# A change to a kernel

A Trainium2 kernel in raw Bass. Each change is traced through the code before it is run; then its result is given, and at the end why.

## The inputs

From the reference program:

~~~python
D_MODEL = 1024
BATCH = 1
SEQ = 1024
DEPTH = 2
QBLOCK = 128
WINDOW = 128
EPS = 1e-6
ROPE_THETA = 10000.0
MLA_HEADS = D_MODEL // 128
MLA_Q_RANK = D_MODEL // 4
MLA_KV_RANK = D_MODEL // 8
MLA_NOPE = 64
MLA_ROPE = 32
MLA_V = 64
SWA_HEADS = D_MODEL // 128
SWA_KV_HEADS = SWA_HEADS // 4
SWA_HEAD_DIM = 64
FOX_HEADS = D_MODEL // 64
FOX_HEAD_DIM = 64
FOX_WIDTH = FOX_HEADS * FOX_HEAD_DIM
FORGET_BIAS_INIT = 2.0
EVEN_WIDTH = MLA_HEADS * MLA_V + SWA_HEADS * SWA_HEAD_DIM
EVEN_SPLITS = (MLA_Q_RANK, MLA_KV_RANK, MLA_ROPE, SWA_HEADS * SWA_HEAD_DIM,
               SWA_KV_HEADS * SWA_HEAD_DIM, SWA_KV_HEADS * SWA_HEAD_DIM, EVEN_WIDTH)
ODD_SPLITS = (FOX_WIDTH, FOX_WIDTH, FOX_WIDTH, FOX_HEADS, FOX_WIDTH)
N_EVEN = (DEPTH + 1) // 2
N_ODD = DEPTH // 2
DEPTH_2 = 1
MIX_WIDTH = D_MODEL
MLSTM_WIDTH = D_MODEL // 2
MLSTM_HEADS = 4
MLSTM_HEAD_DIM = MLSTM_WIDTH // MLSTM_HEADS
CHUNK = 64
CONV_WIDTH = 4
POOL_WIDTH = MIX_WIDTH - MLSTM_WIDTH
MEM_LEN = 256
def setup_inputs(seed=0):
    out = dict(first_inputs(seed))
    for name, value in second_inputs(seed + 1).items():
        if name != "x":
            out[name + "_2"] = value
    return out
def setup_inputs(seed=0):
    import zlib
    import numpy as np
    out = dict(_drawn_inputs(seed))
    spreads = {}
    factors = {'e_g_in': 3.056,
     'e_g_q_a': 8.0,
     'e_g_kv_a': 8.0,
     'e_sinks': 36.514,
     'b_i_2': 64.0,
     'head_norm_g_2': 4.912,
     'router_bias_2': 2.912,
     'ln_moe_b_2': 2.853,
     'o_g_in': 8.0,
     'o_b_f': 5.364,
     'pool_scale_2': 3.677}
    for name, (base, spread) in spreads.items():
        noise = np.random.default_rng([zlib.crc32(name.encode()), seed]).standard_normal(out[name].shape)
        drawn = base * np.exp(spread * noise) if base else spread * noise
        out[name] = __import__('jax').numpy.asarray(drawn.astype(out[name].dtype))
    for name, factor in factors.items():
        out[name] = (out[name] * factor).astype(out[name].dtype)
    return out
~~~

## The kernel

This version passes the check below. Parts that the changes do not touch are left out, as marked.

~~~python
from contextlib import ExitStack
import concourse.bass as bass
from concourse import mybir
F32 = mybir.dt.float32
BF16 = mybir.dt.bfloat16
I32 = mybir.dt.int32
U32 = mybir.dt.uint32
ALU = mybir.AluOpType
ACT = mybir.ActivationFunctionType
AXX = mybir.AxisListType.X
MUL, ADD, SUB, MAX, MIN = ALU.mult, ALU.add, ALU.subtract, ALU.max, ALU.min
S = 1024
D = 1024
NT = 8
NK = 8
EPS = 1e-6
LN_EPS = 1e-5
ALPHA = 2.0 ** 0.25
# ... lines 19 to 36 left out
C_TI = 896
# ... lines 38 to 42 left out
KW = 256
class Event:
    def __init__(self, sem, base=0):
        self.sem, self.base, self.n = sem, base, 0
    def block(self, n):
        at = self.n
        self.n += n
        return at
    def again(self, n=0):
        at = self.block(n)
        return Event(self.sem, self.base + at)
# ... lines 54 to 60 left out
    def wait_ge(self, event, value):
        if value > self.seen.get(id(event), 0):
            self.eng.wait_ge(event.sem, event.base + value)
            self.seen[id(event)] = value
class Chain:
    def __init__(self, eng, sem):
        self.eng, self.sem, self.n = eng, sem, 0
# ... lines 68 to 70 left out
    def done(self):
        self.eng.wait_ge(self.sem, self.n)
def program(nc, x, positions, e_g_in, e_w_in, e_g_q_a, e_w_q_up, e_g_kv_a, e_w_kv_up, e_sinks, e_w_out,
# ... lines 74 to 78 left out
    with ctx:
        def event(name):
            return Event(ctx.enter_context(nc.semaphore(name)))
        vec, act, pe, pool, sync = nc.vector, nc.scalar, nc.tensor, nc.gpsimd, nc.sync
        A = ctx.enter_context(nc.sbuf_tensor("arena", [128, 52920], F32))
# ... lines 84 to 86 left out
        IDX = ctx.enter_context(nc.sbuf_tensor("slots", [128, 32], I32))
        PUT = ctx.enter_context(nc.sbuf_tensor("places", [128, 32], I32))
# ... lines 89 to 96 left out
        x5 = nc.dram_tensor("x5_scratch", (S + 384, D), F32).ap()
# ... lines 98 to 104 left out
        HT = area(32 * KW).rearrange("p (k s) -> p k s", k=8)
        OT = area(32 * KW).rearrange("p (k s) -> p k s", k=8)
        WR = [area(16 * KW) for _ in range(4)]
        X0 = top[0]
        XB = [area(4 * KW) for _ in range(3)]
        SCR = area(60 * KW)
        CST = area(C_N)
# ... lines 112 to 114 left out
        def scr(kb, words):
            return SCR[:, int(kb * KW):int(kb * KW) + words]
        def bank(b, n=1):
            return PS[:, 512 * b:512 * (b + n)]
# ... lines 119 to 156 left out
        turns = (0, 2, 3, 1)
# ... lines 158 to 167 left out
        V = Waits(vec)
        C = Waits(act)
        P = Waits(pe)
        G = Waits(pool)
        Y = Waits(sync)
        vs = Chain(vec, c_v.sem)
        cs = Chain(act, c_a.sem)
        gs = Chain(pool, event("pool_step").sem)
        sq_done, eps_done, pow_done = event("squares_summed"), event("variance"), event("root")
        xn_done, x_turned = event("tile_normed"), event("tile_turned")
        ht_a, ht_v = event("turned_out_by_act"), event("turned_out_by_dve")
        proj_done, res_done = event("projected"), event("added")
        d_x = [event(f"x_landed_{i}") for i in range(3)]
        d_sx = [event(f"x_stored_{i}") for i in range(3)]
        d_sn = [event(f"normed_stored_{i}") for i in range(2)]
        d_c = event("constants_landed")
        d_pos = event("positions_landed")
        d_g = event("gains_landed")
# ... lines 186 to 193 left out
        def load(dst, src, event):
            sync.dma_start(dst, src, allow_slow_non_contiguous=True).then_inc(event.sem, 16)
# ... lines 196 to 198 left out
        def root(y, v):
            return pool.tensor_tensor(y, v, mhalf[:, 0:v.shape[1]], ALU.pow)
# ... lines 201 to 204 left out
        XN = [scr(52, 1024), scr(56, 1024)]
# ... lines 206 to 339 left out
        def act_entry_squares(t):
            C.wait_ge(d_x[t % 3], 16 * (t // 3 + 1))
            C.wait_ge(x_turned, 2 * t - 2)
            act.activation(XN[t % 2], XB[t % 3], ACT.Square, scale=1.0 / 32.0,
                           accum_out=ent[t % 3][:, 0:1]).then_inc(sq_done.sem, 1)
        def act_entry():
            act_entry_squares(0)
            act_entry_squares(1)
            for i in range(NT + 2):
                if i >= 2:
# ... lines 350 to 354 left out
                    act.activation(cn[:, 256:384], lb[:, 256:384], ACT.Square, scale=128.0 ** -0.5,
                                   accum_out=s[:, 1:2]).then_inc(lat_sq.sem, 1)
# ... lines 357 to 510 left out
        class Pairs:
# ... lines 512 to 544 left out
            def turned(self, eng, key):
# ... lines 546 to 740 left out
        def act_mla_exponentials(s):
            n, a8 = 128 * (s % 8 + 1), at8[s % 6]
            for h in range(2):
# ... lines 744 to 747 left out
                act.activation(mla.weights(s, h)[:, 0:n], bank(2 * h, 2)[:, 0:n], ACT.Exp, bias=a8[:, h:h + 1],
                               accum_out=a8[:, 2 + h:3 + h]).then_inc(ex_done.sem, 1)
# ... lines 750 to 902 left out
        def act_swa():
# ... lines 904 to 906 left out
            for s in range(32 + 3):
                if s < 32:
# ... lines 909 to 911 left out
                    for h in range(2):
                        act.activation(sw3[:, h, lo:256], sw3[:, h, lo:256], ACT.Exp, bias=a8[:, h:h + 1],
                                       accum_out=a8[:, 4 + h:5 + h])
# ... lines 915 to 994 left out
        class Step:
            def __init__(self, sq):
                self.eps, self.pow, self.xn = eps_done.block(NT), pow_done.block(NT), xn_done.block(NT)
                self.sq = sq_done.block(NT) if sq else None
                self.turn, self.a, self.v = x_turned.block(2 * NT), ht_a.block(NT), ht_v.block(NT)
                self.proj, self.res = proj_done.block(NT), res_done.block(NT)
# ... lines 1001 to 1017 left out
        def act_out_squares(st, i, stored):
# ... lines 1019 to 1022 left out
            act.activation(XN[i % 2], XB[i % 3], ACT.Square, scale=1.0 / 32.0,
                           accum_out=ent[i % 3][:, 0:1]).then_inc(sq_done.sem, 1)
# ... lines 1025 to 1057 left out
            def bank(self, p, i):
                return bank((7 * (p - self.first) + i) % 4)
# ... lines 1060 to 1092 left out
        def pe_out_pairs(st, names, before, more=None, ahead=None, late={}, begun=0, behind=None, turned=None):
# ... lines 1094 to 1132 left out
        def act_pairs_rms(st, before, stored, made=0, ahead=None):
# ... lines 1134 to 1150 left out
        def act_pairs_ln(st, before, xb, ahead=None, between=None, behind=None):
# ... lines 1152 to 1201 left out
        def dve_pairs_rms(st, names, before, xb, gains, made=0):
# ... lines 1203 to 1241 left out
        def pool_pairs(st, names, before, xb, root_of, last=None):
# ... lines 1243 to 1281 left out
        def pool_ln_root(st, i):
            s = lnst[i % 3]
            G.wait_ge(eps_done, st.eps + i + 1)
            root(s[:, 15:16], s[:, 14:15]).then_inc(pow_done.sem, 1)
# ... lines 1286 to 1296 left out
        def act_shares(i, dst, b, lo=0, hi=512):
            C.wait_ge(shares_made, i + 1)
            act.activation(dst[:, lo:hi], b[:, lo:hi], ACT.Copy).then_inc(shares_out.sem, 1)
# ... lines 1300 to 1306 left out
        def sp_out1():
# ... lines 1308 to 1311 left out
            for t in range(NT):
                Y.wait_ge(res_done, out1.res + t + 1)
                sync.dma_start(x1[128 * t:128 * t + 128, :], XB[t % 3]).then_inc(d_sx[t % 3].sem, 16)
                if t + 3 < NT:
                    Y.wait_ge(xn_done, out1.xn + t + 1)
# ... lines 1317 to 1335 left out
        NLK = tiled(XB[2][:, 0:128], 8)
# ... lines 1337 to 1467 left out
        def pe_fox_unit(unit, ks=range(8)):
# ... lines 1469 to 1476 left out
        def act_fox_unit(unit):
# ... lines 1478 to 1480 left out
            act.activation((QF, KF)[j][0][:, 512 * n:512 * n + 512], fox_bank(unit), ACT.Copy,
                           scale=(0.125, 1.0)[j]).then_inc(ring_a.sem, 1)
# ... lines 1483 to 1513 left out
        def act_quad_first(n):
# ... lines 1515 to 1518 left out
            act.activation(c11, bank(6 + 7 * n % 2), ACT.Copy, scale=f).then_inc(quad_a.sem, 1)
        def act_gate_tanh(q):
            for n in range(2):
                C.wait_ge(quad_v, 14 * q + (7, 5)[n])
                C.wait_ge(gates_done, 2 * q - 1 + n)
                act.activation(GX[n], OT[:, q, 512 * n:512 * n + 512], ACT.Tanh, scale=0.5).then_inc(tanh_done.sem, 1)
# ... lines 1525 to 1688 left out
        def act_fox_scores(u, blocks):
            p, g = u // 2, u % 2
            for b, h in blocks:
                if b < 4 * g:
# ... lines 1693 to 1695 left out
                    act.activation(sx(g, h, b, 0)[:, 0, :], fox_bank(("s", u, b, h)), ACT.Identity,
                                   bias=NLK[:, b, 2 * p + h:2 * p + h + 1]).then_inc(ring_a.sem, 1)
# ... lines 1698 to 1703 left out
        def act_fox():
# ... lines 1705 to 1709 left out
            act.activation(NLC[0:16, :], NLC[0:16, :], ACT.Ln, bias=1.0).then_inc(ff_exp.sem, 1)
# ... lines 1711 to 1713 left out
            for u in range(FOX_STEPS):
# ... lines 1715 to 1717 left out
                if u % 2:
                    C.wait_ge(vt_turned, u)
                    C.wait_ge(st_pv, u - 1)
                    act.activation(VF[:, 0:4, :], tiled(bank(4), 4), ACT.Copy).then_inc(vt_a.sem, 1)
                    C.wait_ge(vt_turned, u + 1)
                    act.activation(VF[:, 4:8, :], tiled(bank(5), 4), ACT.Copy).then_inc(vt_a.sem, 1)
# ... lines 1724 to 1803 left out
        def dve_fox():
# ... lines 1805 to 1825 left out
            vec.tensor_scalar(XB[2][:, 0:128], bank(5)[:, 0:128], -1.0, None, MUL).then_inc(lc_out.sem, 1)
# ... lines 1827 to 1893 left out
        def sp_out2():
# ... lines 1895 to 1897 left out
            for t in range(NT):
                Y.wait_ge(xn_done, out2.xn + t + 1)
                sync.dma_start(x2[128 * t:128 * t + 128, :], XN[t % 2]).then_inc(d_sn[t % 2].sem, 16)
# ... lines 1901 to 1914 left out
            def bank(self, key):
                i = self.of[key][0]
                if self.first is not None:
                    return bank(self.first if i == 0 else 6 + (i - 1) % 2)
                return bank(6 + i % 2)
# ... lines 1920 to 1950 left out
        PSC = stats(4)
# ... lines 1952 to 2065 left out
        def act_mix_tanh(h, w):
            C.wait_ge(conv_done, 2 * h + w + 1)
            C.wait_ge(silu_done, 2 * h + w)
            act.activation(EX, CV[h % 2][w], ACT.Tanh, scale=0.5).then_inc(conv_exp.sem, 1)
        def act_mix_qk(h, w, n):
# ... lines 2071 to 2073 left out
            act.activation(zb[:, 3 + 512 * n:515 + 512 * n], mix.bank(("qk"[w], h, n)), ACT.Copy).then_inc(f_a.sem, 1)
        def act_mix_vo(h, t):
# ... lines 2076 to 2080 left out
            act.activation(VO[h % 2][:, t, 130:258], zb[:, 128:256], ACT.Tanh, scale=0.5).then_inc(f_a.sem, 1)
# ... lines 2082 to 2154 left out
        def act_mix_gates_1():
# ... lines 2156 to 2160 left out
            act.activation(EXg, EXg, ACT.Ln, bias=1.0).then_inc(gate_act.sem, 1)
# ... lines 2162 to 2282 left out
        def act_mix_turned(i):
            h, t = i // 8, i % 8
            C.wait_ge(hn_turned, i + 1)
            act.activation(OT[:, h, 128 * t:128 * t + 128], bank(4)[:, 0:128], ACT.Copy).then_inc(hn_out.sem, 1)
        def act_mixer():
# ... lines 2288 to 2305 left out
            for s in range(32 + 1):
                if s < 32:
                    h, t = s // 8, s % 8
                    C.wait_ge(em_mask, s + 1)
                    act.activation(EM[s % 4], EM[s % 4], ACT.Exp, bias=GC[:, t, h:h + 1]).then_inc(em_exp.sem, 1)
# ... lines 2311 to 2325 left out
        def dve_chunk(i):
# ... lines 2327 to 2352 left out
            vec.tensor_scalar(s[:, 10:11], s[:, 9:10], LN_EPS, None, ADD).then_inc(ch_eps.sem, 1)
# ... lines 2354 to 2394 left out
        def pool_mixer():
            for i in range(32):
                s = NUM[i % 5][:, 136:152]
                G.wait_ge(ch_eps, i + 1)
                root(s[:, 11:12], s[:, 10:11]).then_inc(ch_root.sem, 1)
# ... lines 2400 to 2417 left out
        def act_pools(s):
            for piece in POOLS.get(s, ()):
                if piece[0] == "u":
# ... lines 2421 to 2426 left out
                    act.activation(UP[1 - g % 2][:, 512 * n:512 * n + 512], mix.bank(piece), ACT.Copy).then_inc(f_a.sem, 1)
                else:
                    g = piece[1]
                    C.wait_ge(z_done, 24)
                    for n in range(2):
                        mix.made(C, ("pm", g, n))
                        act.activation(OT[:, 4 + g, 512 * n:512 * n + 512], mix.bank(("pm", g, n)), ACT.Identity,
                                       scale=PSC[:, g:g + 1]).then_inc(f_a.sem, 1)
# ... lines 2435 to 2455 left out
        lnst = [stats(18) for _ in range(3)]
        GN_L, BN_L = scr(44, 1024), scr(48, 1024)
        def dve_layer_stats(s, buf, eps=LN_EPS):
# ... lines 2459 to 2463 left out
            vec.tensor_scalar(s[:, 14:15], s[:, 13:14], eps, None, ADD).then_inc(eps_done.sem, 1)
        def sp_out_ln(st, src, *dst, late=None):
            for t in range(NT):
                if t == NT - 1 and late is not None:
                    late()
                Y.wait_ge(xn_done, st.xn + t + 1)
                for d in dst:
                    sync.dma_start(d[128 * t:128 * t + 128, :], XN[t % 2]).then_inc(d_sn[t % 2].sem, 16)
                if t + 3 < NT:
                    load_tile(src, t + 3, st)
        def dve_layer_norm(st, t, gains, stored, per):
            s, buf, xn = lnst[t % 3], XB[t % 3], XN[t % 2]
            V.wait_ge(d_g, gains)
            V.wait_ge(x_turned, st.turn + 2 * t - 2)
            if t >= 2:
                V.wait_ge(d_sn[t % 2], stored[t % 2] + per * (t // 2))
            vs(vec.scalar_tensor_tensor(xn, buf, s[:, 12:13], GN_L, SUB, MUL))
            V.wait_ge(pow_done, st.pow + t + 1)
            vs.done()
            if t == NT - 1:
                vec.scalar_tensor_tensor(xn[:, 0:512], xn[:, 0:512], s[:, 15:16], BN_L[:, 0:512], MUL,
                                         ADD).then_inc(xn_half.sem, 1)
                vec.scalar_tensor_tensor(xn[:, 512:1024], xn[:, 512:1024], s[:, 15:16], BN_L[:, 512:1024], MUL,
                                         ADD).then_inc(xn_done.sem, 1)
            else:
                vec.scalar_tensor_tensor(xn, xn, s[:, 15:16], BN_L, MUL, ADD).then_inc(xn_done.sem, 1)
        def dve_pairs_ln(st, names, before, gains, stored, per=16):
# ... lines 2491 to 2590 left out
        def act_cross_quad(n):
            C.wait_ge(qx_made, 7 * n + 1)
            act.activation(cross_places(n)[0], bank(7 * n % 4), ACT.Copy, scale=1.0 / 16.0).then_inc(qx_first.sem, 1)
# ... lines 2594 to 2661 left out
        def pe_cross():
# ... lines 2663 to 2679 left out
            for s in range(NT + 2):
                if s < NT:
                    P.wait_ge(xe_done, s - 1)
                    sc = bank(2 * (s % 2), 2)
                    for h in range(4):
                        for k in range(2):
                            m = mm(sc[:, 256 * h:256 * h + 256], OT[:, 2 * h + k, 128 * s:128 * s + 128], KX[:, 2 * h + k, :],
                                   k == 0, k == 1)
                    m.then_inc(xs_done.sem, 1)
                for c in CROSS_VALUES.get(s, ())[:2]:
# ... lines 2690 to 2696 left out
                for c in CROSS_VALUES.get(s, ())[2:]:
# ... lines 2698 to 2700 left out
        def pe_cross_values(g, c):
# ... lines 2702 to 2706 left out
            for k in range(2):
                m = mm(bank(6 + n % 2), VX[:, k, 128 * c:128 * c + 128], HT[:, 2 * (c // 2) + k, 512 * g:512 * g + 512],
                       k == 0, k == 1)
            m.then_inc(xv_done.sem, 1)
        def act_cross_values(g, c):
            if c % 2 == 0:
                C.wait_ge(xv_done, 8 * g + c + 1)
                act.activation(OT[:, c, 512 * g:512 * g + 512], bank(6), ACT.Copy).then_inc(ox_a.sem, 1)
        def dve_cross_values(g, c):
            if c % 2:
                V.wait_ge(xv_done, 8 * g + c + 1)
                vec.tensor_copy(OT[:, c, 512 * g:512 * g + 512], bank(7)).then_inc(ox_v.sem, 1)
        def act_cross_memory():
            for t in range(2):
                for half in range(2):
                    C.wait_ge(mem_turned, 2 * t + half + 1)
                    act.activation(MT[:, 4 * half:4 * half + 4, 128 * t:128 * t + 128], tiled(bank(4 + half), 4),
                                   ACT.Copy).then_inc(mem_a.sem, 1)
        def act_cross_keys(j, c):
            xu.made(C, ("k", j, c))
            act.activation(KX[:, 4 * j + c, :], xu.bank(("k", j, c))[:, 0:256], ACT.Copy).then_inc(f_a.sem, 1)
# ... lines 2728 to 2731 left out
        def act_cross():
# ... lines 2733 to 2739 left out
            for s in range(NT + 2):
                for c in CROSS_VALUES.get(s, ())[:2]:
                    act_cross_values(*c)
                if 1 <= s <= NT:
                    t = s - 1
                    C.wait_ge(px_turned, 2 * t + 1)
                    act.activation(HT[:, 0:4, 128 * t:128 * t + 128], tiled(bank(4), 4), ACT.Copy).then_inc(px_a.sem, 1)
                if s < NT:
# ... lines 2748 to 2750 left out
                    for h in range(4):
                        m = act.activation(PX[s % 2][:, 256 * h:256 * h + 256], sc[:, 256 * h:256 * h + 256], ACT.Exp,
                                           bias=e[:, h:h + 1], accum_out=e[:, 4 + h:5 + h])
                    m.then_inc(xe_done.sem, 1)
                for c in CROSS_VALUES.get(s, ())[2:]:
                    act_cross_values(*c)
        def dve_cross():
# ... lines 2758 to 2766 left out
            for s in range(NT + 2):
# ... lines 2768 to 2771 left out
                for c in CROSS_VALUES.get(s, ())[:2]:
                    dve_cross_values(*c)
                if 1 <= s <= NT:
                    t = s - 1
                    V.wait_ge(px_turned, 2 * t + 2)
                    vec.tensor_copy(HT[:, 4:8, 128 * t:128 * t + 128], tiled(bank(5), 4)).then_inc(px_v.sem, 1)
# ... lines 2778 to 2786 left out
                for c in CROSS_VALUES.get(s, ())[2:]:
# ... lines 2788 to 2790 left out
        g_out4 = d_g.block(32)
        x_out4 = x_block()
        s_out4 = [d.block(32 * 4) for d in d_sn]
        x4_stored = over(*d_sn)
        r_done = event("routed")
        out4_over = over(res_done, xn_done, ht_a, ht_v, x_turned, r_done) + out4.over
        RS = [OT[:, n, 0:512] for n in range(2)]
        RBs = scr(0.5, 16)
        IO = scr(0.5625, 128)
        d_r = d_aug[3].again()
        WD = [scr(24, 2048), scr(32, 2048)]
        d_d = [d.again() for d in d_aug[0:2]]
        def load_expert(e):
            buf = wgu[e]
            load_k(buf[:, :, 0:256], w_gate_2[0][ORDER[e]], d_w[turns[e % 4]])
            load_k(buf[:, :, 256:512], w_up_2[0][ORDER[e]], d_w[turns[e % 4]])
        def load_down(e):
            load_k(tiled(WD[e % 2], 2), w_down_2[0][ORDER[e]], d_d[e % 2])
        def sp_out4():
            Y.wait_ge(qx_made, 28)
            load_expert(0)
            load_expert(1)
# ... lines 2813 to 2815 left out
            load(GN_L, row(ln_x_g_2[0]), d_g)
            load(BN_L, row(ln_x_b_2[0]), d_g)
            for t in range(3):
                load_tile(x3, t, out4)
            load(WF[:, :, 0:16], router_w_2.rearrange("(k p) c -> p k c", p=128), d_r)
            load(RBs, row(router_bias_2), d_r)
            load(IO, cst[:, C_N:C_N + 128], d_r)
            def first_down():
                Y.wait_ge(out4.made, 28)
                load_down(0)
                load_down(1)
            sp_out_ln(out4, x3, x4, x5, late=first_down)
            load_expert(2)
            load_expert(3)
        def pe_route(t):
# ... lines 2831 to 2833 left out
            elif t == 5:
                pe_route_sum(0, range(4))
            elif t == 6:
# ... lines 2837 to 2839 left out
            elif t == 7:
# ... lines 2841 to 2849 left out
        def act_route_most():
            act_shares(5, RS[1], bank(7), 0, 384)
            C.wait_ge(r_done, 7)
            act.activation(SCO[:, 0:112], bank(6)[:, 0:112], ACT.Exp, scale=-1.0).then_inc(r_exp.sem, 1)
# ... lines 2854 to 2867 left out
        GSL, WHO = rt(32), rt(32)
# ... lines 2869 to 2876 left out
        flag_done, r_grow, r_gs, gs_done = event("flag_known"), event("slot_gate_row"), event("slot_gates_summed"), event("slot_gates_known")
        def v3(a, c):
            return a.rearrange("p (t c) -> p t c", c=c)
        def act_route():
            act_shares(6, RS[1], bank(4), 384, 512)
            C.wait_ge(r_done, NT)
            act.activation(SCO[:, 112:128], bank(5)[:, 112:128], ACT.Exp, scale=-1.0).then_inc(r_exp.sem, 1)
            C.wait_ge(r_lo, 1)
            act.activation(tiled(WHERE, 16)[:, :, 32:64], tiled(BLK, 16), ACT.Identity,
                           scale=CST[:, C_TI:C_TI + 1]).then_inc(r_lo.sem, 1)
# ... lines 2887 to 2904 left out
        def dve_route():
# ... lines 2906 to 2911 left out
            for i_ in range(2):
                vs(vec.tensor_scalar(HIC[:, 8 * i_:8 * i_ + 8], CST[:, C_TI:C_TI + 8], CST[:, C_TI:C_TI + 1], -float(S),
# ... lines 2914 to 3006 left out
            vec.tensor_scalar(IDX[:, :], WHO, float(S), float(S - 1), ADD, MIN).then_inc(r_index.sem, 1)
            vs(vec.scalar_tensor_tensor(GSL, WHO, 0.0, KIND, ALU.is_ge, MUL))
            vs.done()
            vec.scalar_tensor_tensor(PUT[:, :], WHO, float(S), GSL, ADD, ADD).then_inc(r_index.sem, 1)
# ... lines 3011 to 3020 left out
            vs(vec.tensor_scalar(GM, GM, 1.0 / ALPHA, None, MUL))
# ... lines 3022 to 3033 left out
        def dve_slot_gates():
# ... lines 3035 to 3046 left out
            vec.tensor_reduce(GSL, bank(6)[:, 0:96].rearrange("p (i c) -> p c i", c=32), AXX, ADD).then_inc(gs_done.sem, 1)
            V.wait_ge(gs_done, 1)
        GEX = [scr(40, 2 * NS), scr(41.5, 2 * NS)]
        HTs = [scr(43 + 1.5 * i, 2 * NS) for i in range(3)]
        YS = [scr(48, 1024), scr(52, 1024), scr(20, 1024)]
        OTf = [OT[:, k, :] for k in range(8)]
        XG = OTf[0:4]
        XT = [tiled(A[:, 12288 + 2048 * i:12288 + 2048 * i + 8 * NS], 8) for i in range(2)]
        d_xg = [event(f"rows_landed_{i}") for i in range(4)]
        d_put = event("rows_added_to_tokens")
        xg_turned, xt_a, xt_v = event("rows_turned"), event("rows_out_by_act"), event("rows_out_by_dve")
        gu_half, gu_done, ge_exp, ht_done = event("gate_projected"), event("up_projected"), event("gate_tanh"), event("hidden")
        dn_done, ys_a, ys_v = event("down_projected"), event("down_out_by_act"), event("down_out_by_dve")
        g_moe = d_g.block(32)
# ... lines 3061 to 3063 left out
        def column(i):
            e = ORDER[2 * (i // 3)]
            return (2 * e, 2 * (e + 4), 2 * e + 1)[i % 3]
        def gather(j):
            c = block_of(j)
            G.wait_ge(xg_turned, 2 * (j - 3))
# ... lines 3070 to 3075 stand in the diff
            meet(G, out4_over)
            G.wait_ge(r_index, 1)
# ... lines 3078 to 3107 stand in the diff
                P.wait_ge(xt_a, j)
                P.wait_ge(xt_v, j)
            turn_tile(XG[j % 4], xg_turned, turned_bank(j), turned_bank(j) + 1)
        def turned_bank(j):
            return 2 if j == 1 else 4
        def pe_moe_down(x):
# ... lines 3114 to 3120 stand in the diff
                    m = mm(bank((2, 6)[i % 2] + n), HTs[x % 3][:, NS * k:NS * k + 128], wd[:, k, 512 * n:512 * n + 512],
                           k == 0, k == 1)
                if n == 0 and x % 2 == 0 and x < 14:
                    pe_moe_turn(3 * (x // 2) + 4)
# ... lines 3125 to 3131 stand in the diff
                        for side in range(2):
                            m = mm(bank((2, 6)[i % 2] + n)[64 * side:64 * side + 64, :],
                                   HTs[(x - 1 + side) % 3][:, NS * k + 128:NS * k + 192],
                                   tiled(WD[side], 2)[:, k, 512 * n:512 * n + 512], k == 0, k == 1)
                m.then_inc(dn_done.sem, 1)
        def pe_moe():
# ... lines 3138 to 3142 left out
            for x in range(17):
                y = x // 2
                if x < 16:
# ... lines 3146 to 3155 left out
                    m.then_inc(gu_done.sem, 1)
                if x == 0:
                    pe_slot_gates()
                    P.wait_ge(gs_done, 1)
# ... lines 3160 to 3163 left out
        def moe_turned(eng, copy, j, k0, src, done):
            y = j // 3
            if j % 3 == 1:
                eng.wait_ge(gu_done, 2 * y)
                for side in range(2):
                    m = copy(XT[side][:, k0:k0 + 4, 128:192], tiled(src, 4)[:, :, 64 * side:64 * side + 64])
            else:
                x = 2 * y + j % 3 // 2
                eng.wait_ge(gu_done, x - 1)
                m = copy(XT[x % 2][:, k0:k0 + 4, 0:128], tiled(src, 4))
            m.then_inc(done.sem, 1)
        def act_moe_turned(j):
            C.wait_ge(xg_turned, 2 * j + 1)
            moe_turned(C, lambda dst, src: act.activation(dst, src, ACT.Copy), j, 0, bank(turned_bank(j)), xt_a)
# ... lines 3178 to 3183 left out
        def act_moe():
            meet(C, out4_over)
            C.wait_ge(r_index, 2)
            for j in range(2):
                act_moe_turned(j)
            for x in range(17):
                if x < 16:
# ... lines 3191 to 3205 stand in the diff
        def dve_moe():
            meet(V, out4_over)
            for j in range(2):
                dve_moe_turned(j)
            dve_slot_gates()
            for x in range(17):
                if x < 16:
                    ge = GEX[x % 2]
# ... lines 3214 to 3241 stand in the diff
            load(OT, x4.rearrange("(t p) c -> p t c", p=128), fb_x4)
            for e in range(16):
                Y.wait_ge(fb_y, 8 * (e - 1))
                wb = tiled(WR[e % 2], 8)
# ... lines 3246 to 3254 stand in the diff
                P.wait_ge(fb_w[e % 2], 48 * (e // 2 + 1))
                for t in range(NT):
# ... lines 3257 to 3263 stand in the diff
                    m.then_inc(fb_z.sem, 1)
                    P.wait_ge(fb_h, i + 1)
                    P.wait_ge(fb_tc, i - 1)
                    for k in range(2):
# ... lines 3268 to 3270 left out
                    P.wait_ge(fb_add, i - 1)
# ... lines 3272 to 3277 left out
        def act_all():
            for i in range(128):
                C.wait_ge(fb_z, i + 1)
                C.wait_ge(fb_t, i - 1)
                act.activation(HS[i % 2][:, 256:512], bank(6 + i % 2)[:, 0:256], ACT.Exp, scale=-1.0).then_inc(fb_x.sem, 1)
# ... lines 3283 to 3290 stand in the diff
                hs, zb = HS[i % 2], bank(6 + i % 2)
                V.wait_ge(fb_x, i + 1)
                vf(vec.tensor_scalar(hs[:, 256:512], hs[:, 256:512], 1.0, None, ADD))
                vf.done()
                vf(vec.reciprocal(hs[:, 256:512], hs[:, 256:512]))
                vf.done()
                vf(vec.scalar_tensor_tensor(hs[:, 0:256], hs[:, 256:512], gw3[:, t, e:e + 1], zb[:, 0:256], MUL, MUL))
                vf.done()
                vec.tensor_tensor(hs[:, 0:256], hs[:, 0:256], zb[:, 256:512], MUL).then_inc(fb_h.sem, 1)
                V.wait_ge(fb_y, i + 1)
# ... lines 3301 to 3357 stand in the diff
            sp_fox_first()
            sp_out1()
            sp_fox()
# ... lines 3361 to 3366 left out
        def pe_program():
# ... lines 3368 to 3377 left out
            pe_out_pairs(out3, ("out 3a", "out 3b"), mix_used, ahead=pe_cross_ahead,
                         late={(0, 1): pe_mix_last_30, (0, 3): pe_mix_last_31, (3, 0): lambda: P.wait_ge(hn_out, 32),
                               (3, 5): lambda: pe_cross_memory(0), (3, 6): lambda: pe_cross_memory(1)},
                         turned=lambda: P.wait_ge(mem_a, 4))
# ... lines 3382 to 3433 left out
        more = nc.values_load(FLG[0:1, 0:1], min_val=0, max_val=1)
        with nc.If(more == 1):
            sp_all()
# ... lines 3437 to 3450 stand in the diff
        'w_xo_2', 'ln_x_g_2', 'ln_x_b_2', 'router_w_2', 'router_bias_2', 'w_gate_2', 'w_up_2', 'w_down_2',
        'ln_moe_g_2', 'ln_moe_b_2']
def constants():
# ... lines 3454 to 3472 left out
def kernel(**inputs):
# ... lines 3474 to 3486 left out
    args.append(nc.dram_tensor("out_0_dram", (1, S, D), F32, kind="ExternalOutput").ap())
# ... lines 3488 to 3490 left out
~~~

## The check

Each version is built for the chip and then run in the instruction-level simulator with its race detector on. The run must end, and the outputs must be finite and agree with the reference within bounds. A version can fail by a data race, a semaphore race, a deadlock, NaN or inf, wrong values, a read of memory that it has not written, or a refusal by the build. The simulator fills memory that was never written with NaN and refuses most reads of bytes that still belong to an earlier tile.

## Change 1, to the kernel above

~~~diff
--- before.py
+++ after.py
@@ -3070,6 +3070,99 @@
             pool.indirect_dma_start(out=XG[j % 4], out_offset=None, in_=x4,
                                     in_offset=bass.IndirectOffsetOnAxis(ap=IDX[:, c:c + 1].bitcast(U32), axis=0)
                                     ).then_inc(d_xg[j % 4].sem, 16)
+        UNITS = NT + 6
+        mean_known, last_sq, last_gain = event("mean_known"), event("last_squares"), event("last_gained")
+        n_eps, n_pow, n_xn = eps_done.block(UNITS), pow_done.block(UNITS), xn_done.block(UNITS)
+        mean_known.block(UNITS)
+        last_sq.block(UNITS)
+        d_in = [d.again() for d in (*d_x, d_sn[0])]
+        d_out = [d_sn[1].again()] + [event(f"output_stored_{i}") for i in range(3)]
+        for d_ in d_xg:
+            d_.block(96)
+        d_base = [d.again() for d in d_xg] + [event(f"last_rows_landed_{i}") for i in range(2)]
+        FREE = [[WR[turns[i]][:, 1024 * k:1024 * k + 1024] for k in range(4)] for i in range(3)]
+        def unit_in(u):
+            return OTf[4 + u % 4] if u < NT else FREE[1 + (u - NT) // 3][(u - NT) % 3]
+        def unit_out(u):
+            return FREE[0][u % 4] if u < NT + 4 else FREE[u - NT - 3][3]
+        def unit_column(u):
+            return column(u - NT + 18)
+        def units_at(x, place):
+            return {(13, "turned"): (0, 1), (14, "gated"): (3,), (14, "turned"): (4,), (15, "gated"): (7,)}.get((x, place), ())
+        def units_behind(i):
+            return {18: (2,), 19: (5,), 20: (6,)}.get(i, ())
+        def load_unit(t):
+            load(unit_in(t), x5[128 * t:128 * t + 128, :], d_in[t % 4])
+        def store_unit(t):
+            Y.wait_ge(xn_done, n_xn + t + 1)
+            sync.dma_start(out[0][128 * t:128 * t + 128, :], unit_out(t)).then_inc(d_out[t % 4].sem, 16)
+        def act_unit(u):
+            a = lnst[u % 3]
+            if u < NT:
+                C.wait_ge(d_in[u % 4], 16 * (u // 4 + 1))
+            elif u < NT + 3:
+                C.wait_ge(d_base[u - NT], 16)
+            else:
+                C.wait_ge(ys_v, u - NT + 19)
+            C.wait_ge(xn_done, n_xn + u - 2)
+            C.wait_ge(last_sq, u)
+            act.activation(XB[2], unit_in(u), ACT.Copy, scale=-1.0 / D, accum_out=a[:, 1:2]).then_inc(mean_known.sem, 1)
+            C.wait_ge(mean_known, u + 1)
+            act.activation(XB[2], unit_in(u), ACT.Square, bias=a[:, 1:2], accum_out=a[:, 2:3]).then_inc(last_sq.sem, 1)
+        def dve_unit_gain(u):
+            a = lnst[u % 3]
+            V.wait_ge(d_g, g_moe + 32)
+            V.wait_ge(mean_known, u + 1)
+            if 4 <= u < NT + 4:
+                V.wait_ge(d_out[u % 4], 16 * (u // 4))
+            vec.scalar_tensor_tensor(unit_out(u), unit_in(u), a[:, 1:2], XB[0], ADD, MUL).then_inc(last_gain.sem, 1)
+            V.wait_ge(last_sq, u + 1)
+            vec.tensor_scalar(a[:, 3:4], a[:, 2:3], 1.0 / D, LN_EPS / ALPHA ** 2, MUL, ADD).then_inc(eps_done.sem, 1)
+        def dve_unit_out(u):
+            V.wait_ge(pow_done, n_pow + u + 1)
+            V.wait_ge(last_gain, u + 1)
+            vec.scalar_tensor_tensor(unit_out(u), unit_out(u), lnst[u % 3][:, 4:5], XB[1], MUL, ADD).then_inc(xn_done.sem, 1)
+        def dve_unit(u):
+            dve_unit_gain(u)
+            if u:
+                dve_unit_out(u - 1)
+        def dve_rows_added(i):
+            c, z = column(i), unit_in(i - 21 + NT + 3)
+            V.wait_ge(dn_done, i + 1)
+            V.wait_ge(d_base[i - 18], 16)
+            for h in range(2):
+                m = vec.scalar_tensor_tensor(z[:, 512 * h:512 * h + 512], bank((2, 6)[i % 2] + h), GSL[:, c:c + 1],
+                                             z[:, 512 * h:512 * h + 512], MUL, ADD)
+            m.then_inc(ys_v.sem, 1)
+        def pool_unit_root(u):
+            a = lnst[u % 3]
+            G.wait_ge(eps_done, n_eps + u + 1)
+            root(a[:, 4:5], a[:, 3:4]).then_inc(pow_done.sem, 1)
+        def pool_unit_rows(u):
+            c = unit_column(u)
+            G.wait_ge(gu_done, 14 if u < NT + 3 else 15)
+            pool.indirect_dma_start(out=unit_in(u), out_offset=None, in_=x5[0:S, :],
+                                    in_offset=bass.IndirectOffsetOnAxis(ap=IDX[:, c:c + 1].bitcast(U32), axis=0)
+                                    ).then_inc(d_base[u - NT].sem, 16)
+        def pool_unit_put(u):
+            c = unit_column(u)
+            if u < NT + 3:
+                for d in d_out:
+                    G.wait_ge(d, 32)
+            else:
+                G.wait_ge(d_put, 384)
+            G.wait_ge(xn_done, n_xn + u + 1)
+            pool.indirect_dma_start(out=out[0], out_offset=bass.IndirectOffsetOnAxis(
+                ap=PUT[:, c:c + 1].bitcast(U32), axis=0), in_=unit_out(u), in_offset=None,
+                bounds_check=S - 1, oob_is_err=False).then_inc(d_put.sem, 16)
+        def pool_put(i):
+            c = column(i)
+            G.wait_ge(ys_a, i + 1)
+            G.wait_ge(ys_v, i + 1)
+            G.wait_ge(d_put, 48 * (i // 3))
+            pool.indirect_dma_start(out=x5, out_offset=bass.IndirectOffsetOnAxis(
+                ap=PUT[:, c:c + 1].bitcast(U32), axis=0), in_=YS[i % 3], in_offset=None,
+                compute_op=ADD).then_inc(d_put.sem, 16)
         def pool_moe():
             for d, n in x4_stored:
                 G.wait_ge(d, n)
@@ -3078,30 +3171,59 @@
             for j in range(4):
                 gather(j)
             G.wait_ge(r_index, 2)
-            for y in range(8):
+            for y in range(7):
                 for j in range(3 * y + 4, min(3 * y + 7, 24)):
                     gather(j)
-                for i in range(3 * y, 3 * y + 3):
-                    c = column(i)
-                    G.wait_ge(ys_a, i + 1)
-                    G.wait_ge(ys_v, i + 1)
-                    G.wait_ge(d_put, 48 * y)
-                    pool.indirect_dma_start(out=x5, out_offset=bass.IndirectOffsetOnAxis(
-                        ap=PUT[:, c:c + 1].bitcast(U32), axis=0), in_=YS[i % 3], in_offset=None,
-                        bounds_check=1407, oob_is_err=False, compute_op=ADD).then_inc(d_put.sem, 16)
+                if y < 6:
+                    for i in range(3 * y, 3 * y + 3):
+                        pool_put(i)
+            pool_unit_root(0)
+            pool_unit_root(1)
+            pool_put(18)
+            for u in (2, 3, 4):
+                pool_unit_root(u)
+            pool_put(19)
+            pool_unit_root(5)
+            pool_put(20)
+            pool_unit_root(6)
+            G.wait_ge(d_put, 336)
+            for u in (8, 11, 9, 12, 10, 13):
+                pool_unit_rows(u)
+            pool_unit_root(7)
+            pool_unit_root(8)
+            pool_unit_root(9)
+            pool_unit_put(8)
+            pool_unit_root(10)
+            pool_unit_put(9)
+            pool_unit_put(10)
+            pool_unit_root(11)
+            pool_unit_root(12)
+            pool_unit_put(11)
+            pool_unit_root(13)
+            pool_unit_put(12)
+            pool_unit_put(13)
         def sp_moe():
             meet(Y, out4_over)
             for d, n in x4_stored:
                 Y.wait_ge(d, n)
             load(XB[0], row(ln_moe_g_2[0]), d_g)
             load(XB[1], row(ln_moe_b_2[0]), d_g)
-            for x in range(1, 16):
+            for x in range(1, 13):
                 Y.wait_ge(gu_done, x)
-                if x + 3 < 16:
-                    load_expert(x + 3)
-                if x + 1 < 16:
-                    Y.wait_ge(dn_done, 3 * ((x - 1) // 2 + 1))
-                    load_down(x + 1)
+                load_expert(x + 3)
+                Y.wait_ge(dn_done, 3 * ((x - 1) // 2 + 1))
+                load_down(x + 1)
+            Y.wait_ge(d_put, 288)
+            for t in range(4):
+                load_unit(t)
+            for t in range(4):
+                store_unit(t)
+                load_unit(t + 4)
+            Y.wait_ge(dn_done, 21)
+            load_down(14)
+            load_down(15)
+            for t in range(4, NT):
+                store_unit(t)
         def pe_moe_turn(j):
             P.wait_ge(d_xg[j % 4], 16 * (j // 4 + 1))
             if j != 1:
@@ -3114,7 +3236,7 @@
             wd, i = tiled(WD[x % 2], 2), 3 * (x // 2) + x % 2
             P.wait_ge(ht_done, x + 1)
             P.wait_ge(d_d[x % 2], 16 * (x // 2 + 1))
-            P.wait_ge(ys_a, i - 1)
+            P.wait_ge(ys_a, min(i - 1, 21))
             P.wait_ge(ys_v, i - 1)
             for n in range(2):
                 for k in range(2):
@@ -3125,7 +3247,7 @@
             m.then_inc(dn_done.sem, 1)
             if x % 2:
                 i += 1
-                P.wait_ge(ys_a, i - 1)
+                P.wait_ge(ys_a, min(i - 1, 21))
                 P.wait_ge(ys_v, i - 1)
                 for n in range(2):
                     for k in range(2):
@@ -3191,15 +3313,24 @@
                     C.wait_ge(gu_half, x + 1)
                     C.wait_ge(ht_done, x - 1)
                     act.activation(GEX[x % 2], bank(0)[:, 0:2 * NS], ACT.Tanh, scale=0.5).then_inc(ge_exp.sem, 1)
+                for u in units_at(x, "gated"):
+                    act_unit(u)
                 for j in moe_turns(x):
                     act_moe_turned(j)
+                for u in units_at(x, "turned"):
+                    act_unit(u)
                 for i in moe_downs(x):
-                    c = column(i)
-                    C.wait_ge(dn_done, i + 1)
-                    C.wait_ge(gs_done, 1)
-                    C.wait_ge(d_put, 48 * ((i - 3) // 3 + 1))
-                    act.activation(YS[i % 3][:, 0:512], bank((2, 6)[i % 2]), ACT.Identity,
-                                   scale=GSL[:, c:c + 1]).then_inc(ys_a.sem, 1)
+                    if i < 21:
+                        c = column(i)
+                        C.wait_ge(dn_done, i + 1)
+                        C.wait_ge(gs_done, 1)
+                        C.wait_ge(d_put, 48 * ((i - 3) // 3 + 1))
+                        act.activation(YS[i % 3][:, 0:512], bank((2, 6)[i % 2]), ACT.Identity,
+                                       scale=GSL[:, c:c + 1]).then_inc(ys_a.sem, 1)
+                    for u in units_behind(i):
+                        act_unit(u)
+            for u in range(NT, UNITS):
+                act_unit(u)
         def dve_moe_turned(j):
             V.wait_ge(xg_turned, 2 * j + 2)
             moe_turned(V, vec.tensor_copy, j, 4, bank(turned_bank(j) + 1), xt_v)
@@ -3214,28 +3345,50 @@
                     V.wait_ge(ge_exp, x + 1)
                     vs(vec.scalar_tensor_tensor(ge, ge, 1.0, bank(0)[:, 0:2 * NS], ADD, MUL))
                     vs.done()
+                    for u in units_at(x, "gated"):
+                        dve_unit(u)
                     V.wait_ge(gu_done, x + 1)
                     V.wait_ge(dn_done, 3 * ((x - 3) // 2 + 1))
                     vec.scalar_tensor_tensor(HTs[x % 3], ge, 0.5, bank(1)[:, 0:2 * NS], MUL, MUL).then_inc(ht_done.sem, 1)
                 for j in moe_turns(x):
                     dve_moe_turned(j)
+                for u in units_at(x, "turned"):
+                    dve_unit(u)
                 for i in moe_downs(x):
-                    c = column(i)
-                    V.wait_ge(dn_done, i + 1)
-                    V.wait_ge(d_put, 48 * ((i - 3) // 3 + 1))
-                    vec.tensor_scalar(YS[i % 3][:, 512:1024], bank((3, 7)[i % 2]), GSL[:, c:c + 1], None, MUL).then_inc(ys_v.sem, 1)
+                    if i < 21:
+                        c = column(i)
+                        V.wait_ge(dn_done, i + 1)
+                        V.wait_ge(d_put, 48 * ((i - 3) // 3 + 1))
+                        vec.tensor_scalar(YS[i % 3][:, 512:1024], bank((3, 7)[i % 2]), GSL[:, c:c + 1], None, MUL).then_inc(ys_v.sem, 1)
+                    for u in units_behind(i):
+                        dve_unit(u)
+                if x == 15:
+                    dve_unit(8)
+                    dve_rows_added(21)
+                    dve_unit(9)
+                    dve_unit(10)
+            dve_rows_added(22)
+            dve_rows_added(23)
+            dve_unit(11)
+            dve_unit(12)
+            dve_unit(13)
+            dve_unit_out(13)
         fb_w = [d.again() for d in d_w[0:2]]
         for d_, n_ in ((xg_turned, 48), (xt_a, 24), (ht_done, 16), (dn_done, 24), (ge_exp, 16)):
             d_.block(n_)
         fb_z, fb_h, fb_t, fb_tc, fb_y, fb_add, fb_x = (
             e.again() for e in (proj_done, ht_done, xg_turned, xt_a, dn_done, res_done, ge_exp))
+        fb_mean, fb_sq, fb_eps, fb_pow, fb_xn = (e.again() for e in (mean_known, last_sq, eps_done, pow_done, xn_done))
         fb_end, fb_st, fb_step, fb_x4 = event("all_summed"), event("all_stored"), event("all_step"), event("all_tokens_landed")
         vf = Chain(vec, fb_step.sem)
         gw3 = v3(GWt, 16)
         HS = [scr(40 + 2 * i, 512) for i in range(2)]
         HF = [scr(44 + 2 * i, 256) for i in range(2)]
         def sp_all():
-            Y.wait_ge(d_put, 384)
+            Y.wait_ge(d_put, 432)
+            for d in d_out:
+                Y.wait_ge(d, 32)
+            Y.wait_ge(xn_done, n_xn + UNITS)
             Y.wait_ge(xg_turned, 48)
             Y.wait_ge(gu_done, 16)
             Y.wait_ge(dn_done, 24)
@@ -3246,9 +3399,9 @@
                 load_k(wb[:, :, 0:256], w_gate_2[0][e], fb_w[e % 2])
                 load_k(wb[:, :, 256:512], w_up_2[0][e], fb_w[e % 2])
                 load_k(tiled(WD[e % 2], 2), w_down_2[0][e], fb_w[e % 2])
-            Y.wait_ge(fb_end, 1)
             for t in range(NT):
-                sync.dma_start(x5[128 * t:128 * t + 128, :], OT[:, t, :]).then_inc(fb_st.sem, 16)
+                Y.wait_ge(fb_xn, t + 1)
+                sync.dma_start(out[0][128 * t:128 * t + 128, :], HT[:, t, :]).then_inc(fb_st.sem, 16)
         def pe_all():
             for e in range(16):
                 wb, wd = tiled(WR[e % 2], 8), tiled(WD[e % 2], 2)
@@ -3257,7 +3410,7 @@
                     i = 8 * e + t
                     P.wait_ge(fb_h, i - 1)
                     if i == 0:
-                        P.wait_ge(ys_a, 24)
+                        P.wait_ge(ys_a, 21)
                         P.wait_ge(ys_v, 24)
                     for k in range(NK):
                         m = mm(bank(6 + i % 2), HT[:, k, 128 * t:128 * t + 128], wb[:, k, :], k == 0, k == 7)
@@ -3283,8 +3436,18 @@
                 C.wait_ge(fb_t, i + 1)
                 C.wait_ge(fb_y, i - 1)
                 act.activation(HF[i % 2], bank(4 + i % 2)[:, 0:256], ACT.Copy).then_inc(fb_tc.sem, 1)
+            C.wait_ge(fb_add, 128)
+            for t in range(NT):
+                C.wait_ge(fb_xn, t)
+                C.wait_ge(fb_sq, t)
+                act.activation(XB[2], OTf[t], ACT.Copy, scale=-1.0 / D, accum_out=lnst[0][:, 1:2]).then_inc(fb_mean.sem, 1)
+                C.wait_ge(fb_mean, t + 1)
+                act.activation(XB[2], OTf[t], ACT.Square, bias=lnst[0][:, 1:2], accum_out=lnst[0][:, 2:3]).then_inc(fb_sq.sem, 1)
+        def pool_all():
+            for t in range(NT):
+                G.wait_ge(fb_eps, t + 1)
+                root(lnst[0][:, 4:5], lnst[0][:, 3:4]).then_inc(fb_pow.sem, 1)
         def dve_all():
-            V.wait_ge(d_put, 384)
             V.wait_ge(fb_x4, 16)
             for i in range(128):
                 e, t = i // 8, i % 8
@@ -3301,57 +3464,24 @@
                 V.wait_ge(fb_add, i)
                 vec.tensor_tensor(OT[:, t, :], OT[:, t, :], bank(2 * (i % 2), 2), ADD).then_inc(fb_add.sem, 1)
             V.wait_ge(fb_add, 128)
+            for t in range(NT):
+                a, o = lnst[0], HT[:, t, :]
+                V.wait_ge(fb_mean, t + 1)
+                vf(vec.scalar_tensor_tensor(o, OTf[t], a[:, 1:2], XB[0], ADD, MUL))
+                V.wait_ge(fb_sq, t + 1)
+                vec.tensor_scalar(a[:, 3:4], a[:, 2:3], 1.0 / D, LN_EPS / ALPHA ** 2, MUL, ADD).then_inc(fb_eps.sem, 1)
+                V.wait_ge(fb_pow, t + 1)
+                vf.done()
+                vec.scalar_tensor_tensor(o, o, a[:, 4:5], XB[1], MUL, ADD).then_inc(fb_xn.sem, 1)
+            V.wait_ge(fb_xn, NT)
             vec.memset(GSL, 0.0).then_inc(fb_end.sem, 1)
         def all_end(eng):
             eng.wait_ge(fb_end, 1)
             eng.wait_ge(fb_st, 16 * NT)
-        mean_known, last_sq, last_gain = event("mean_known"), event("last_squares"), event("last_gained")
-        fin = Step(False)
-        d_fin = [event(f"sum_landed_{t}") for t in range(NT)]
-        d_out = event("output_stored")
-        LAST = [HT[:, t, :] for t in range(NT)]
         def sp_last():
-            Y.wait_ge(d_put, 384)
-            Y.wait_ge(xg_turned, 48)
-            Y.wait_ge(gu_done, 16)
-            for t in range(NT):
-                load(OTf[t], x5[128 * t:128 * t + 128, :], d_fin[t])
-            for t in range(NT):
-                Y.wait_ge(xn_done, fin.xn + t + 1)
-                sync.dma_start(out[0][128 * t:128 * t + 128, :], LAST[t]).then_inc(d_out.sem, 16)
-            Y.wait_ge(d_out, 16 * NT)
-        def pool_last():
-            for t in range(NT):
-                s = lnst[t % 3]
-                G.wait_ge(eps_done, fin.eps + t + 1)
-                root(s[:, 4:5], s[:, 3:4]).then_inc(pow_done.sem, 1)
-        def act_last():
-            for t in range(NT):
-                s = lnst[t % 3]
-                C.wait_ge(d_fin[t], 16)
-                C.wait_ge(xn_done, fin.xn + t - 2)
-                C.wait_ge(last_sq, t - 1)
-                cs(act.activation(YS[2 * t % 3], OTf[t], ACT.Copy, accum_out=s[:, 0:1]))
-                cs.done()
-                act.activation(s[:, 1:2], s[:, 0:1], ACT.Copy, scale=-1.0 / D).then_inc(mean_known.sem, 1)
-                C.wait_ge(mean_known, t + 1)
-                act.activation(YS[(2 * t + 1) % 3], OTf[t], ACT.Square, bias=s[:, 1:2], accum_out=s[:, 2:3]).then_inc(last_sq.sem, 1)
-        def dve_last_out(t):
-            s = lnst[t % 3]
-            V.wait_ge(pow_done, fin.pow + t + 1)
-            V.wait_ge(last_gain, t + 1)
-            vec.scalar_tensor_tensor(LAST[t], LAST[t], s[:, 4:5], XB[1], MUL, ADD).then_inc(xn_done.sem, 1)
-        def dve_last():
-            V.wait_ge(d_g, g_moe + 32)
-            for t in range(NT):
-                s = lnst[t % 3]
-                V.wait_ge(mean_known, t + 1)
-                vec.scalar_tensor_tensor(LAST[t], OTf[t], s[:, 1:2], XB[0], ADD, MUL).then_inc(last_gain.sem, 1)
-                V.wait_ge(last_sq, t + 1)
-                vec.tensor_scalar(s[:, 3:4], s[:, 2:3], 1.0 / D, LN_EPS / ALPHA ** 2, MUL, ADD).then_inc(eps_done.sem, 1)
-                if t >= 1:
-                    dve_last_out(t - 1)
-            dve_last_out(NT - 1)
+            for d in d_out:
+                Y.wait_ge(d, 32)
+            Y.wait_ge(d_put, 432)
         def sp_program():
             sp_entry()
             sp_window()
@@ -3437,14 +3567,12 @@
             pe_all()
             act_all()
             dve_all()
+            pool_all()
             for eng in (V, C, P, G, Y):
                 all_end(eng)
         for eng in (V, C, P, G, Y):
             eng.behind_branch()
-        pool_last()
         sp_last()
-        act_last()
-        dve_last()
 _INS = ['x', 'positions', 'e_g_in', 'e_w_in', 'e_g_q_a', 'e_w_q_up', 'e_g_kv_a', 'e_w_kv_up', 'e_sinks', 'e_w_out',
         'o_g_in', 'o_w_in', 'o_b_f', 'o_w_out', 'g_final', 'mem_2', 'w_in_2', 'b_i_2', 'b_f_2', 'conv_qk_2',
         'head_norm_g_2', 'pool_w_2', 'pool_scale_2', 'w_mix_out_2', 'ln_mix_g_2', 'ln_mix_b_2', 'w_xq_2', 'w_xkv_2',
~~~

### Trace

**Step 1. The diff in order.**
- New block after `gather`: 14 "units" of a streamed final layer norm. Inputs are `OTf[4 + u % 4]` or parts of `WR`, outputs are parts of `WR`, scratch is `XB[2]`, statistics are `lnst`. New events are `mean_known`, `last_sq`, `last_gain`, `d_out` and `d_base`.
- `pool_moe`: puts 0 to 20 accumulate into `x5` and lose `bounds_check`. Six row gathers from `x5` and six puts into `out[0]` follow.
- `sp_moe`: loads stop at expert 15, then `x5` tiles are loaded after `d_put` 288 and stored into `out`.
- PE: the `ys_a` waits are capped at 21.
- ACT and DVE: units are interleaved with experts 13 to 16, and columns 21 to 23 are added in SBUF.
- Fallback: it ends with its own norm through `HT`, with a new `pool_all`.
- `pool_last`, `act_last` and `dve_last` go; `sp_last` only waits for stores.

**Step 2. The arithmetic of the scheme.** Units 0 to 7 are whole token tiles. Units 8 to 13 redo the rows of columns 18 to 23. `unit_column(8)` = `column(18)` and `unit_column(13)` = `column(23)`. A token in both 18..20 and 21..23 is gathered after `G.wait_ge(d_put, 336)`, that is 21 puts, so it includes the earlier adds. `dve_rows_added(21)` uses `unit_in(11)` and `d_base[3]`, which match. Puts of units 11 to 13 wait for 384 = 21·16 + 3·16, hence after units 8 to 10. The final 432 is 27·16. The passing code already left three puts of one y unordered, so those columns must name different tokens. The counts close.

**Step 3. Do the waits deadlock?** `load_unit(4)` follows `store_unit(0)`, which needs `xn_done` of unit 0. `dve_unit(1)` at (13, "turned") emits that, after roots 0 and 1. Pool reaches root 0 after put 17 and gathers 22 and 23, whose waits are `xg_turned` 38 and 40. `act_unit(4)` at (14, "turned") needs `load_unit(4)`, which needs only unit 0. `store_unit(3)` needs `dve_unit(4)` and root 3, which precedes put 19. `load_down(14)` waits for `dn_done` 21, the downs through x = 13. The printed lines show no cycle. The exact `moe_downs` and `moe_turns` tables are left out.

**Step 4. The output buffers.** `FREE[0]` is four rows of `WR[0]` (`turns[0]`). If `wgu` follows the same order, that buffer serves experts 0, 4, 8 and 12. Is expert 12 finished before `unit_out(0)` is written? Unit 0 sits at (13, "turned") on DVE, after `V.wait_ge(gu_done, x + 1)` = 14. Closed. `FREE[1]` is expert 13's buffer and `pool_unit_rows` waits for `gu_done` 14; units 11 to 13 use expert 14's and wait for 15. Reuse of `unit_out(4)` waits for `d_out[0]` 16. Closed.

**Step 5. The unit inputs.** Which bytes are `OTf[4..7]`? `HT = area(32 * KW)` is 8192 words and `OT` is the next 8192. The arena has 52920 words, while `HT`, `OT`, four `WR`, three `XB` and `SCR` take 8192 + 8192 + 16384 + 3072 + 15360 = 51200. Only 1720 remain, and `CST` needs over 896 of them. So with areas taken in order, `OT` begins at 8192, or at most about 800 words later. `OTf[4]` begins at 12288 and `OTf[7]` ends at 16384.

**Step 6. Who else owns those words?** `XT = [tiled(A[:, 12288 + 2048 * i:12288 + 2048 * i + 8 * NS], 8) ...]`. The slots are 1.5·256 = 384 words for `2 * NS`, so NS is 192. `XT[0]` is 12288 to 13823, over `OTf[4]` and half of `OTf[5]`. `XT[1]` is 14336 to 15871, over `OTf[6]` and half of `OTf[7]`. The hidden allocator could place areas downward; then word 12288 would fall in `SCR` near `GEX`, so upward is the consistent reading. The removed `sp_last` agrees: it waited for `gu_done` 16 and `xg_turned` 48 before loading `OTf[t]`.

**Step 7. Does a wait order the loads after the last use of `XT`?** `load_unit(0)` to `load_unit(3)` are preceded on SP by `gu_done` 12, `dn_done` 18 and `d_put` 288. `d_put` 288 needs put 17, hence `ys_a`/`ys_v` 18, hence the downs of expert 11. Nothing there implies `gu_done` 15 or 16. The gate and up projections of x = 14 read `XT[0]` and those of x = 15 read `XT[1]`. `moe_turned` writes `XT[x % 2]` for j = 21 and 23, and both sides for j = 22, with waits on `gu_done` only and none on `d_in`. The loads write the same words with no order against the copies of j = 21 and 22 and the matmuls of x = 14.

**Step 8. Could the schedule separate them by chance?** `act_unit(3)` at (14, "gated") reads `OTf[7]` and needs `d_in[3]` at 16. It runs in ACT's iteration 14, before x = 15 is finished, since PE needs ACT's later turned copy and tanh work. `XT[1]` and unit 3 therefore claim the same words in one period. The DMA write is unordered with either the copies into `XT` or the matmuls reading them. Reloading units 4 to 7 repeats this. This is a data race, and values would also be damaged.

**Step 9. DRAM `x5`.** Is `load_unit(t)` ordered with puts 18 to 20? Put 18 follows roots 0 and 1, so tiles 0 and 1 have landed. Tiles 2 and 3 are read without order against put 18, and tiles 4 to 7 even later. The Trainium skill's DMA page states that DMAs are ordered only by waiting on a completion semaphore, and that an accumulate reads its destination and writes it later. The affected rows are rewritten by units 8 to 13, so final values survive this one, but the accesses are still unordered on shared rows. It is a second race.

**Step 10. The remaining places.** `act_unit` Copy with scale −1/D and an accumulator gives −mean; Square with that bias gives centred squares. DVE's `last_gain` waits and the `xn_done` waits of SP and Pool cover `unit_out`. `XB[2]` rewrites are ordered by `last_sq` and `mean_known`. Dropping `bounds_check` matters little if indices stay below 1408, which `x5`'s rows suggest. In the fallback `HT` is overwritten only after `fb_add` 128. These give no earlier fault.

**Step 11. Weighing.** The overlap of `OTf[4..7]` with `XT` is met first and depends on no rare schedule, with the `x5` read against the accumulating put behind it. Both are unordered accesses, so the race detector should report before values are compared. The forecast is a data race.

Verdict before the run: it fails with a data race (chance of passing: 8 in 100).

### Result

The version failed with a data race.

~~~text
RaceCondition: Single-core race (core 0)
WRITE(arena) without proper synchronization with prior op WRITE(arena) which is Activation instruction #1089, but this WRITE is only synchronized with Activation instructions through #1087. The current op is SDMA packets on HWDGE queue of SP (qSPDynamicHW) engines 0,1,2,3,4,5,6,7,8,9,10,11,12,13,14,15 (#234 on engine 0).
Prior Instruction I-10332 : ACT Activation wait:S[up_projected]>=13 out=[dt.float32@arena_set+12288:[[52920, 128], [192, 4], [1, 128]]] in=[dt.float32@banks_set+2048:[[4096, 128], [1, 512]], 0, 1, 0] func=ActivationFunctionType.Copy  update:S[rows_out_by_act]++1
Current Instruction I-448 :  SP DMACopy wait:S[rows_added_to_tokens]>=288 out=[dt.float32@arena_set+12288:[[52920, 128], [1, 1024]]] in=[dt.float32@x5_scratch_set:[[1024, 128], [1, 1024]]] queue=qSPDynamicHW mode=Copy oob_is_err=True cce_op=AluOpType.bypass single_packet=False ant_dge_precooked=True  update:S[x_landed_0]+=16
~~~

## Trying a fix

Steps 5 to 8 found this fault: I-448 is `load_unit(0)` writing word 12288 after `rows_added_to_tokens` 288, unordered with I-10332, the `XT[0]` copy waiting for `up_projected` 13. `OTf[4 + u % 4]` causes it. Step 9's `x5` race is mended too.

~~~diff
--- before.py
+++ after.py
@@ -3083,5 +3083,5 @@
         FREE = [[WR[turns[i]][:, 1024 * k:1024 * k + 1024] for k in range(4)] for i in range(3)]
         def unit_in(u):
-            return OTf[4 + u % 4] if u < NT else FREE[1 + (u - NT) // 3][(u - NT) % 3]
+            return OTf[u % 4] if u < NT else FREE[1 + (u - NT) // 3][(u - NT) % 3]
         def unit_out(u):
             return FREE[0][u % 4] if u < NT + 4 else FREE[u - NT - 3][3]
@@ -3093,4 +3093,5 @@
             return {18: (2,), 19: (5,), 20: (6,)}.get(i, ())
         def load_unit(t):
+            Y.wait_ge(xg_turned, 42 + 2 * min(t, 3))
             load(unit_in(t), x5[128 * t:128 * t + 128, :], d_in[t % 4])
         def store_unit(t):
@@ -3180,7 +3181,9 @@
             pool_unit_root(0)
             pool_unit_root(1)
-            pool_put(18)
             for u in (2, 3, 4):
                 pool_unit_root(u)
+            for d in d_in:
+                G.wait_ge(d, 32)
+            pool_put(18)
             pool_put(19)
             pool_unit_root(5)
~~~

Units move to the `XG` buffers, each loaded only after its last gather, 20 to 23, is turned; `XT` is left alone. Puts 18 to 20 follow all eight loads, and nothing needs them before the 336 wait. The new risk is a cycle: unit 3 now waits for turn 23, whose place in `pe_moe` is left out but likely precedes any need of iteration 14's later work. A hidden further fault is possible. Chance of passing: 77 in 100.

The patched version passed the check.

The run confirms that the patched version builds, ends without a reported race and gives matching values; it was not run on a chip. The patch cures the fault. It gives up starting the tile loads before turns 21 to 23, and overlap of puts 18 to 20 with them. The hunk for `x5` was not tested alone, so it is not proven. The forecast guessed at the place of turn 23 in the left-out lines of `pe_moe`; the run ended, so no cycle arose.

## Why change 1 failed

The rule comes from the message and the Trainium skill's architecture page: engines run independently and only semaphores order them. Before the change, `sp_last` protected these words with `Y.wait_ge(gu_done, 16)`; its `Y.wait_ge(xg_turned, 48)` covered the `XG` buffers, `OTf[0..3]`. A chip would be harmed: expert 14 could multiply token rows, or unit 0 could normalise transposed rows.

The trace in hindsight. The forecast was right. Steps 5 to 7 decided it, and the message confirms the upward allocation that step 5 assumed. Recounted, 51200, 1720, 192, 13823 and 15871 hold. Three details are false, and none bears on the verdict. Step 1 calls `mean_known`, `last_sq`, `last_gain` and `d_out` new events, but the first three are moved up from the removed final stage, and `d_out` replaces a single event of that name there. Step 1 also speaks of experts 13 to 16, but the experts end at 15; `x` = 16 is only the last turn of the loop. Step 3 has the end of unit 0 in `dve_unit(1)` come after roots 0 and 1, but `dve_unit_out(0)` waits for root 0 only. Step 4 rested on the left-out `wgu`, and step 3 on the left-out `moe_downs` and `moe_turns`. The patched version keeps `FREE` and the unit schedule and passes, which agrees with both closures. The second fault of step 9, `x5` tiles read without order against `pool_put(18)`, is sound by the code, but no run reported it. The patched version removes it by making that put wait for all eight tile loads.

To carry over. When a final stage is moved forward to overlap the main loop, compute the word range of each buffer it borrows, look for other names on those words, and list which waits of the removed stage (here `gu_done` 16 for the words of `XT`, `xg_turned` 48 for those of `XG`) protected them.
